# A change to a kernel

A Trainium2 kernel in raw Bass. Each change is traced through the code before it is run; then its result is given, and at the end why.

## The inputs

From the reference program:

~~~python
D_MODEL = 1024
BATCH = 1
SEQ = 256
DEPTH = 2
SC_GROUPS = 8
SC_WIDTH = 512
SC_WIDTH_CONV = 3
CF_GROUPS = 8
CF_WIDTH = 512
CF_WIDTH_CONV = 31
EV_IN = 3 * SC_WIDTH + 2 * CF_WIDTH
EV_OUT_IN = SC_WIDTH + CF_WIDTH
LRU_HEADS = 8
LRU_WIDTH = 512
LRU_BLOCK = LRU_WIDTH // LRU_HEADS
LRU_CONV = 4
LRU_C = 8.0
DIL_PATTERNS = ((128, 1), (512, 4), (2048, 16))
N_DIL_GROUPS = len(DIL_PATTERNS)
DIL_HEADS = 4
DIL_HEAD_DIM = 64
DIL_OUT = DIL_HEADS * DIL_HEAD_DIM
DIL_QKV = N_DIL_GROUPS * DIL_OUT
ATTN_BLOCK = 128
OD_IN = 2 * LRU_WIDTH + 3 * DIL_QKV
OD_OUT_IN = LRU_WIDTH + DIL_OUT
D_FF = 2816
FFN_CONV = 3
N_EVEN = (DEPTH + 1) // 2
N_ODD = DEPTH // 2
EPS = 1e-6
MIX_WIDTH = D_MODEL
POOL_WIDTH = MIX_WIDTH // 2
POOL_WINDOWS = (2, 4, 8, 16)
POOL_GROUPS = len(POOL_WINDOWS)
POOL_GC = POOL_WIDTH // POOL_GROUPS
N_HEADS = 4
QK_NOPE = 128
QK_ROPE = 64
V_HEAD = 128
QK_HEAD = QK_NOPE + QK_ROPE
MLA_WIDTH = N_HEADS * V_HEAD
Q_LORA = 384
KV_LORA = 256
Q_BLOCK = 128
def setup_inputs(seed=0):
    out = dict(first_inputs(seed))
    for name, value in second_inputs(seed + 1).items():
        if name != "x":
            out[name + "_2"] = value
    return out
def setup_inputs(seed=0):
    import zlib
    import numpy as np
    out = dict(_drawn_inputs(seed))
    spreads = {}
    factors = {'ev_cf_conv_b': 4.728,
     'ev_cf_ln_b': 8.0,
     'od_lru_conv_b': 3.863,
     'od_lru_ba': 32.679,
     'od_lru_bx': 8.0,
     'od_q_norm_g': 8.0,
     'od_k_norm_g': 8.0,
     'ffn_conv_b': 8.0,
     'ada_b_2': 6.86,
     'ffn1_norm_2': 8.0,
     'mix_norm_2': 6.043,
     'pool_scale_2': 6.293,
     'q_a_norm_2': 8.0,
     'kv_a_norm_2': 8.0,
     'ffn2_norm_2': 8.0}
    for name, (base, spread) in spreads.items():
        noise = np.random.default_rng([zlib.crc32(name.encode()), seed]).standard_normal(out[name].shape)
        drawn = base * np.exp(spread * noise) if base else spread * noise
        out[name] = __import__('jax').numpy.asarray(drawn.astype(out[name].dtype))
    for name, factor in factors.items():
        out[name] = (out[name] * factor).astype(out[name].dtype)
    return out
~~~

## The kernel

This version passes the check below. Parts that the changes do not touch are left out, as marked.

~~~python
from contextlib import ExitStack
import concourse.bass as bass
from concourse import mybir
F32 = mybir.dt.float32
F32R = mybir.dt.float32r
BF16 = mybir.dt.bfloat16
I32 = mybir.dt.int32
ALU = mybir.AluOpType
ACT = mybir.ActivationFunctionType
AX = mybir.AxisListType
P = 128
D = 1024
S = 256
KD = D // P
F = 2816
FB = 256
NFB = F // FB
# ... lines 18 to 24 left out
N_ADA = 18
# ... lines 26 to 80 left out
def const_layout():
    at = 0
# ... lines 83 to 87 left out
NCONST = const_layout()
NFIRST = 2 * P + 2
NSEL = 12 * 64
# ... lines 91 to 133 left out
class Steps:
    def __init__(self, eng, sem):
        self.eng, self.sem, self.n = eng, sem, 0
    def mark(self, ins):
        ins.then_inc(self.sem, 1)
        self.n += 1
        return self.n
    def wait(self, n):
        self.eng.wait_ge(self.sem, n)
    def link(self, ins):
        self.wait(self.mark(ins))
def stream():
    base, n = {}, 0
    for name, k in ([("ev_in", 10), ("ev_out", 4), ("ffn0", 33), ("od_in", 13), ("od_out", 4), ("ffn1", 33)]
                    + [(f"{s}{l}", k) for l in range(2) for s, k in
                       (("fa", 33), ("w_in", 5), ("q_b", 2), ("kv_b", 1), ("w_out", 4), ("fb", 33))]):
        base[name] = n
        n += k
    return base, n
U0, NUNITS = stream()
FFNS = ["ffn0", "ffn1", "fa0", "fb0", "fa1", "fb1"]
UNIT_SIZE = {}
for _l in range(2):
    UNIT_SIZE[U0[f"w_in{_l}"] + 2] = KD * 192
# ... lines 158 to 163 stand in the diff
OD_ORDER = list(range(13))
W_ORDER = [2, 3, 4, 0, 1]
FILL, _n = {}, 0
for _name, _k in ([("mix0", 4), ("y_ev", 4), ("ffn0", 4), ("mix1", 4), ("y_od", 3), ("ffn1", 4)]
                  + [(f"{_s}{_l}", _k) for _l in range(2) for _s, _k in
                     (("fa", 4), ("w", 4), ("cqn", 1), ("yw", 4), ("fb", 4))]):
# ... lines 170 to 172 left out
NORMS = ["mix0", "ffn0", "mix1", "ffn1", "fa0", "w0", "fb0", "fa1", "w1", "fb1", "final"]
# ... lines 174 to 177 left out
ADA_SUMS = {"ffn0": 4, "ffn1": 3, "fa0": 4, "fb0": 3, "fa1": 4}
ADA_GAP = {"od": 4, "fa0": 3, "w0": 4, "fa1": 3, "w1": 4}
AC_AT = {"ffn0": 0, "ffn1": 0, "fa0": 1536, "fb0": 0, "fa1": 1536}
ADA_FROM = dict(zip(ADA_GAP, ADA_SUMS))
# ... lines 182 to 198 left out
def build(nc, A, const, out):
    ctx = ExitStack()
    with ctx:
# ... lines 202 to 209 left out
        X = sb("X", [P, KD, S])
# ... lines 211 to 213 left out
        Z = sb("Z", [P, 6720])
        WK = sb("WK", [P, 4608])
# ... lines 216 to 225 left out
        AR = sb("AR", [P, D])
        PR = sb("PR", [P, (NPG - 1) * P + PG_ROWS[-1]])
        MOD = sb("MOD", [P, N_ADA * KD])
        CN = sb("CN", [P, NCONST])
        GM = sb("GM", [P, 6, KD])
        HG = sb("HG", [P, 4, KD])
        CA = sb("CA", [P, KD])
        SM = sb("SM", [P, 48])
# ... lines 234 to 236 left out
        RS = sb("RS", [P, 512])
# ... lines 238 to 240 left out
        PS = ctx.enter_context(nc.psum_tensor("PS", [P, 8, 512], F32))
        def bank(i, a=0, n=512, rows=slice(0, P)):
            return PS[rows, i, a:a + n]
        def banks(i, n):
            return PS[:, i:i + n, :].rearrange("p b c -> p (b c)")
        def cn(name, rows=P):
            a, n = CONST[name]
            return CN[0:rows, a:a + n]
        def pc(name, i=0, n=1):
            return PR[:, PCOL[name] + i:PCOL[name] + i + n]
# ... lines 251 to 259 left out
        mixn_in, const2_in, sel_in = sem("mixn_in"), sem("const2_in"), sem("sel_in")
# ... lines 261 to 286 left out
        fh_ready, fl_ready = sem("fh_ready"), sem("fl_ready")
        z_out = sem("z_out")
        o_done = sem("o_done")
        events = {}
        def ev(name):
            if name not in events:
# ... lines 293 to 299 stand in the diff
            for r, (b, heads) in enumerate(((0, (0, 1, 2, 3)), (1, (0, 1)), (1, (2, 3)))):
                nk = b + 1
                w = 3 * nk * P
                sc, va = [], []
                for i, h in enumerate(heads):
                    half = slice(64 * (h % 2), 64 * (h % 2) + 64)
# ... lines 306 to 313 stand in the diff
                            chain.append((v, (i * w) // P + g * nk + kb))
                    va.append((PS[half, 7, (h // 2) * P:(h // 2 + 1) * P], chain))
                sc.sort(key=lambda e: (e[0] // w) % 2)
                m = mask[:, :, P:2 * P] if b == 0 else mask
                out.append({"b": b, "heads": heads, "w": w, "s": 0, "ns": 3, "pt": 3, "o": 7, "scores": sc,
                            "values": va, "S": (r % 2) * 1536, "PT": 3072, "scale": 1.0,
                            "masks": [(0, 3 * nk * P, m)]})
            return out
        def latent_rounds():
            out = []
            for b in range(NB):
                nk = b + 1
                w = nk * P
                sc, va = [], []
                for h in range(QH):
                    half = slice(64 * (h % 2), 64 * (h % 2) + 64)
                    sc.append((h * w, [
                        (Z[:, ML["QN"] + h * S + b * P:][:, 0:P], Z[:, ML["KN"] + h * S:][:, 0:w]),
                        (Z[half, ML["QR"] + (h // 2) * S + b * P:ML["QR"] + (h // 2) * S + (b + 1) * P],
                         Z[half, ML["KR"]:ML["KR"] + w])]))
                    va.append((bank((0, 3)[b], h * P, P),
                               [(Z[:, ML["V"] + kb * 512 + h * P:][:, 0:P], h * nk + kb) for kb in range(nk)]))
                sc.sort(key=lambda e: (e[0] // w) % 2)
                out.append({"b": b, "heads": tuple(range(QH)), "w": w, "s": b, "ns": nk, "pt": 3 - 2 * b, "o": (0, 3)[b],
# ... lines 338 to 352 left out
        def _(sp):
# ... lines 354 to 374 left out
            def load_ffn(name, gate, up, down):
                n0 = U0[name]
                gate, up = (w.rearrange("(k p) n -> p k n", p=P) for w in (gate, up))
# ... lines 378 to 401 left out
            sp.dma_start(CN[:, NFIRST:], const[:, NFIRST:NCONST]).then_inc(const2_in, 16)
# ... lines 403 to 438 left out
        def _(pool):
# ... lines 440 to 447 left out
            def add_squares(name):
                v, sq = 4 * NORMS.index(name), cols(WK, 0, KD)
# ... lines 450 to 456 left out
                    for c in (2, 3):
                        pool.wait_ge(sq_ready, v + c + 1)
                        pool.tensor_tensor(sq[:, 2 * c, :], sq[:, 2 * c, :], sq[:, 2 * c + 1, :],
                                           ALU.add).then_inc(sq_sum, 1)
            for name in ("mix0", "ffn0", "mix1"):
                add_squares(name)
# ... lines 463 to 469 stand in the diff
            pool.dma_start(PW[:], A["pool_w_2"][1].rearrange("g c d -> c g d")).then_inc(aux_in[2], 16)
            for name in ("fb0", "fa1", "w1", "fb1", "final"):
                add_squares(name)
        @block.tensor
        def _(pe):
            mm = pe.matmul
            H, F = (HH, HL), (FH, FL)
            def raw_unit(n, dst, shift, first=None, between=None, narrow=P):
                w = weights(n, KD)
                rows = (P, narrow)
                width = RW if shift else S
                v = 4 * NORMS.index(first) if first else 0
                parts = (range(6), range(6, KD)) if first else (range(KD),)
                for part in parts:
                    for m in range(2):
                        for k in part:
                            if first and m == 0 and k % 2 == 0:
                                pe.wait_ge(hr_ready, v + k // 2 + 1)
                            for a in (0, 1):
                                mm(bank(dst + m, 0, width, slice(0, rows[m])), lhsT=w(a, k, m * P, rows[m]), rhs=XH[:, k, 0:width],
                                   start=k == 0 and a == 0, stop=False, skip_group_check=True)
                if first:
                    between()
                for part in parts:
                    for m in range(2):
                        for k in part:
                            if first and m == 0 and k % 2 == 0:
                                pe.wait_ge(lr_ready, v + k // 2 + 1)
                            last = mm(bank(dst + m, 0, S, slice(0, rows[m])), lhsT=w(0, k, m * P, rows[m]), rhs=XL[:, k, :],
                                      start=False, stop=k == KD - 1, skip_group_check=True)
                last.then_inc(w_used, 1)
            def product(dst, lhs, rhs, k_tiles, first=True, fill=None):
# ... lines 502 to 504 left out
                for i, (k, a, b) in enumerate(order):
                    if fill and k % 2 == 0 and a == 0:
                        pe.wait_ge((hh_ready, h_ready)[b], FILL[fill] + k // 2 + 1)
# ... lines 508 to 510 left out
            def paired(bk, lhs, k_tiles, fill=None):
                if fill:
                    for k in range(k_tiles):
                        if k % 2 == 0:
                            pe.wait_ge(hh_ready, FILL[fill] + k // 2 + 1)
# ... lines 516 to 518 left out
                    for k in range(k_tiles):
                        if k % 2 == 0:
                            pe.wait_ge(h_ready, FILL[fill] + k // 2 + 1)
# ... lines 522 to 529 left out
            def spin(n, bk=5):
                for _ in range(n):
                    mm(pairs(bank(bk), P), lhsT=ZB[:], rhs=over(ZB[:], 4), start=True, stop=True)
            def weights(n, k_tiles, off=0):
                pe.wait_ge(split_done, n + 1 + 6 * off)
                v = [w[:, n % SPL, 0:UNIT_SIZE.get(n, UNIT)].rearrange("p (k n) -> p k n", k=k_tiles)
                     for w in (wh, wl)]
                return lambda part, k, a, m: v[part][:, k, a:a + m]
            def ada_sum_rows(name, bk):
                n, at = ADA_GAP[name], AC_AT[ADA_FROM[name]]
                if ADA[name]:
                    pe.wait_ge(ada_out, ADA[name])
                pe.wait_ge(ada_sum, KD * (ADA[name] + n))
                for h in range(2):
                    for v in range(n):
                        last = mm(bank(bk + h, 0, 512, slice(0, 4)), lhsT=cn("pick")[:, 3 - v:7 - v],
                                  rhs=Z[:, at + v * D + 512 * h:at + v * D + 512 * h + 512], start=v == 0, stop=v == n - 1)
                last.then_inc(ada_rows, 1)
            def ada_turn(name, bk):
                pe.wait_ge(ada_taken, list(ADA_GAP).index(name) + 1)
                for t in range(KD):
                    last = pe.transpose(bank(bk, 4 * t, 4), AR[0:4, t * P:(t + 1) * P], cn("ident")[0:4, 0:4])
                last.then_inc(ada_used, 1)
            def norm(name):
                parts = (0, 4, 6) if name not in SUM_PARTS else (0, 4, 5, 6, 7)
                for i, t in enumerate(parts):
# ... lines 556 to 559 left out
                    last = mm(bank(7, 0, S), lhsT=cn("ones"), rhs=cols(WK, 0, KD)[:, t, :],
                              start=i == 0, stop=i == len(parts) - 1)
                last.then_inc(stat, 1)
            def project(n, bk, k_tiles=KD, fill=None, token=False, narrow=P):
                w = weights(n, k_tiles)
                for m in range(2):
                    if token:
                        last = product(bank(bk, m * S, S), lambda p, k: H[p][:, k, m * P:(m + 1) * P],
                                       lambda p, k: w(p, k, 0, 256), k_tiles)
                    else:
                        c = narrow if m else P
# ... lines 571 to 580 stand in the diff
                            last = mm(bank(bk, m * S, S), lhsT=w(a, k, m * P, P), rhs=H[b][:, k, :],
                                      start=m == 0 and k == 0 and i == 0, stop=False, skip_group_check=True)
                if second:
                    last.then_inc(w_used, 1)
            def ffn(f, name):
                n0, fb = U0[FFNS[f]], f * NFB
                shift = name not in ("ffn0", "ffn1")
                def wide(n, bk, off=0, fill=None):
                    w = weights(n, KD, off)
                    for m in range(2):
                        last = paired(bk + m, lambda p, k: w(p, k, m * P, P), KD, fill=None if m else fill)
                    last.then_inc(w_used, 1)
                def down(n, par, j, off=0, ends=False, begins=False):
                    w = weights(n, 2, off)
                    pe.wait_ge(fl_ready, j + (fb + 2))
                    rhs = lambda b, k: TF[b][:, k, :] if begins else F[b][par][:, k, :]
                    for m in range(KD):
                        for i, (k, a, b) in enumerate((k, a, b) for k in range(2) for a, b in ((0, 0), (0, 1), (1, 0))):
                            last = mm(bank(m // 2, (m % 2) * S, S), lhsT=w(a, k, m * P, P), rhs=rhs(b, k),
# ... lines 600 to 610 left out
                if name == "ffn1":
                    pe.wait_ge(ada_out, ADA["od"] + ADA_GAP["od"])
                pe.wait_ge(root, NORMS.index(name) + 1)
                raw_unit(n0 + 1, 6, shift)
                pe.wait_ge(g_sum, fb + 1)
                raw_unit(n0 + 2, 4, shift)
                pe.wait_ge(u_sum, fb + 1)
                raw_unit(n0 + 3, 6, shift)
                down(n0 + 4, 0, 0, begins=True)
                def block(j, b, off=0):
                    pe.wait_ge(g_sum, j + fb)
# ... lines 622 to 624 left out
                    pe.wait_ge(u_sum, j + fb)
# ... lines 626 to 631 left out
                if name in ADA_GAP:
                    pe.wait_ge(g_sum, fb + NFB)
# ... lines 634 to 673 left out
            pe.transpose(bank(4, 0, KD), AR[0:KD, 640:768], cn("ident")[0:KD, 0:KD]).then_inc(ev("mixn_turned"), 1)
# ... lines 675 to 718 left out
            project(U0["ev_out"] + 3, 3)
            ffn(0, "ffn0")
            def qk_stat(i):
                pe.wait_ge(z_out, 9 + 4 + i + 1)
                mm(bank(7, rows=slice(0, 12)), lhsT=cn("heads")[:, 10 - 2 * i:22 - 2 * i],
                   rhs=WK[:, (i % 2) * 512:(i % 2 + 1) * 512], start=i == 0, stop=i == 5).then_inc(ev("qk_stat"), 1)
            first_units(U0["od_in"], "mix1")
            for u in range(3, 13):
                pe.wait_ge(z_out, 9 + {3: 1, 4: 1, 5: 3, 6: 3}.get(u, u - 3))
                project(U0["od_in"] + u, (u - 3) % 4, fill="mix1" if u == 3 else None, token=u >= 10)
                if u == 3:
                    ada_sum_rows("od", 6)
                if u in (3, 4):
                    pe.wait_ge(aux_in[0], 16 * 16)
                    for t in (2 * u - 6, 2 * u - 5):
# ... lines 734 to 736 left out
                        mm(bank(4 + t % 2, 0, S), lhsT=PW[:, t, :], rhs=T[:, t, :], start=True, stop=True)
                        mm(bank(4 + t % 2, S, S), lhsT=PX[:, t, :], rhs=T[:, t, :], start=True,
                           stop=True).then_inc(ev("lru_gates"), 1)
                if u == 5:
                    ada_turn("od", 6)
                if 5 <= u <= 10:
                    qk_stat(u - 5)
                if u == 11:
                    pe.wait_ge(ev("lru_tanh"), 4)
                    pe.wait_ge(ada_out, ADA["od"] + ADA_GAP["od"])
                    pe.wait_ge(z_out, 20)
# ... lines 748 to 775 stand in the diff
                n0 = U0[f"w_in{l}"]
                raw_unit(n0, 5, True, first=f"w{l}", between=lambda: norm(f"w{l}"))
                raw_unit(n0 + 1, 0, True)
                raw_unit(n0 + 2, 2, True, narrow=64)
                for u in range(3, 5):
                    if u == 4:
                        pe.wait_ge(ev("mq_raw"), 3 * l + 1)
                    project(n0 + u, u + 1, fill=f"w{l}" if u == 3 else None)
                    if u == 3:
                        pe.wait_ge(ev("mq_sq"), 3 * l + 3)
                        for a, c, k in ((0, 0, 3), (3, S, 2)):
                            for t in range(k):
                                last = mm(bank(7, c, S), lhsT=cn("ones"), rhs=cols(WK, 0, 5)[:, a + t, :],
# ... lines 789 to 791 left out
                for i in range(2):
                    w = weights(U0[f"q_b{l}"] + i, 3)
# ... lines 794 to 802 left out
                w = weights(U0[f"kv_b{l}"], 2)
# ... lines 804 to 831 left out
                n0, fill = U0[f"w_out{l}"], f"yw{l}"
# ... lines 833 to 857 left out
        def _(act):
            A_ = act.activation
            act.dma_start(CN[:, 0:NFIRST], const[:, 0:NFIRST]).then_inc(const_in, 16)
            act.dma_start(AR[0:KD, 640:768], A["mix_norm_g"][0].rearrange("(t p) -> t p", p=P)).then_inc(mixn_in, 16)
            act.dma_start(RS[:, S:2 * S].bitcast(I32), A["positions_2"].to_broadcast([P, S])).then_inc(pos_in, 16)
# ... lines 863 to 871 left out
            def raw(name, c, gain, shift=None, after=None):
# ... lines 873 to 881 left out
                for i in {0: (0,), 1: (1,), 2: (), 3: (2, 3)}[c]:
                    A_(cols(WK, 0, KD)[:, 2 * i:2 * i + 2, :], X[:, 2 * i:2 * i + 2, :], ACT.Square).then_inc(sq_ready, 1)
            def ada_take(name, bk):
                act.wait_ge(ada_rows, list(ADA_GAP).index(name) + 1)
                A_(AR[0:4, :].rearrange("p (h c) -> p h c", h=2), PS[0:4, bk:bk + 2, :], ACT.Copy).then_inc(ada_taken, 1)
            def norm(name, shift=None, deferred=None):
# ... lines 888 to 892 left out
                def half(i):
# ... lines 894 to 902 left out
            def fill(chunks, ready):
                for c in chunks:
                    ready(c)
                    A_(HH[:, 2 * c:2 * c + 2, :], T[:, 2 * c:2 * c + 2, :], ACT.Copy).then_inc(hh_ready, 1)
            def out_units(n0, name, gain, shift=None):
                for u in range(4):
                    if u < 3:
                        hi(n0 + u + 3)
                    raw(name, u, gain, shift)
            def ffn(f, chain):
                n0, fb, conv = U0[FFNS[f]], f * NFB, f < 2
                def part(j, par, ng, nu, nd, off=0, mid=None):
                    C = WK[:, par * 512:(par + 1) * 512]
                    G = WK[:, 1024 + par * 512:1536 + par * 512]
                    E = WK[:, 2048 + par * 512:2560 + par * 512]
                    act.wait_ge(w_used, ng + 1 + 6 * off)
                    if not (isinstance(j, int) and j == 0):
                        act.wait_ge(f_ready, j + fb)
# ... lines 921 to 923 left out
                    if conv:
                        act.wait_ge(g_sum, j + (fb + 1))
# ... lines 926 to 932 left out
                    if conv:
                        act.wait_ge(g_tap, 4 * j + (4 * fb + 4))
                    else:
                        act.wait_ge(g_sum, j + (fb + 1))
# ... lines 937 to 944 left out
                    if not (isinstance(j, int) and j == 0):
                        act.wait_ge(fl_ready, j + fb)
                    if not start:
                        A_(pairs(G), PS[:, 6:8, S:], ACT.Copy).then_inc(u_copy, 1)
# ... lines 949 to 951 left out
                    act.wait_ge(f_ready, j + (fb + 2))
                    if isinstance(j, int) and j == 0:
                        A_(TF[0], pairs(G), ACT.Copy).then_inc(fh_ready, 1)
                    else:
                        A_(FP[par][:, 0:512], G, ACT.Copy).then_inc(fh_ready, 1)
# ... lines 957 to 994 left out
            first, second = norm("mix0")
            first()
            def diag(i):
# ... lines 998 to 1000 left out
                A_(DG[:, i % DIAGS, :], cn("ident"), ACT.Copy, scale=pc("cfw", 4 * k + t)).then_inc(ev("cf_diag"), 1)
            n0 = U0["ev_in"]
            for u in range(8):
# ... lines 1004 to 1023 left out
                if u == 5:
# ... lines 1025 to 1028 left out
                    A_(SM[:, 32:36], SM[:, 32:36], ACT.Exp, scale=-1.0).then_inc(ev("lam_exp"), 1)
# ... lines 1030 to 1038 left out
            def ready(c):
                if c < 2:
                    act.wait_ge(ev("y_sc"), 2 * c + 2)
                else:
                    act.wait_ge(ev("y_cf"), 2 * c - 2)
# ... lines 1044 to 1047 left out
            A_(CA[:], pc("c", 0, 8), ACT.Silu).then_inc(ev("silu_c"), 1)
            act.wait_ge(ev("ln_normed"), 1)
            for t in range(4):
                A_(T[:, 4 + t, :], cols(Z, EV["A"], 4)[:, t, :], ACT.Silu, scale=pc("lng", t),
                   bias=pc("lnb", t)).then_inc(ev("y_cf"), 1)
# ... lines 1053 to 1057 left out
            first, second = norm("mix1", deferred=U0["od_in"] + 2)
            n0 = U0["od_in"]
            def lru_tanh(t):
# ... lines 1061 to 1063 left out
                A_(WK[:, 1024 + t * S:1024 + (t + 1) * S], bank(b, S, S), ACT.Tanh, scale=0.5,
                   bias=SM[:, 4 + t:5 + t]).then_inc(ev("lru_tanh"), 1)
            def lru_decay(t):
                act.wait_ge(ev("lru_tanh"), t + 1)
                A_(T[:, 4 + t, :], T[:, 4 + t, :], ACT.Tanh, scale=SM[:, 8 + t:9 + t],
                   bias=SM[:, 8 + t:9 + t]).then_inc(ev("lru_decay"), 1)
            for u in range(13):
# ... lines 1071 to 1079 left out
                elif u < 4:
                    A_(Z[:, OD["G"] + 512 * (u - 2):][:, 0:512], b, ACT.Gelu_apprx_tanh).then_inc(z_out, 1)
                elif u < 10:
                    i = u - 4
                    if i == 0:
                        ada_take("od", 6)
                    A_(Z[:, OD["Q"] + 512 * i:][:, 0:512], b, ACT.Copy).then_inc(ev("qk_out"), 1)
# ... lines 1087 to 1089 left out
                else:
                    A_(cols(Z, OD["V"], 2, QKV)[:, :, 256 * (u - 10):256 * (u - 9)], pairs(b),
                       ACT.Copy).then_inc(z_out, 1)
                if u == 10:
                    act.wait_ge(ev("qk_stat"), 6)
                    A_(RT[0:12, :], bank(7, rows=slice(0, 12)), ACT.Sqrt, bias=cn("eps", 12)).then_inc(ev("qk_root"), 1)
# ... lines 1096 to 1105 left out
                    A_(WK[:, 2048:3072], T[:, 4:8, :].rearrange("p t s -> p (t s)"), ACT.Sqrt).then_inc(ev("lru_sqrt"), 1)
            rounds = dilated_rounds()
            exps, turned = softmax("dil", 0, rounds)
            def taken(r):
                rd = rounds[r]
                act.wait_ge(ev("dil_o"), r + 1)
                t = rd["heads"][0] // 2
# ... lines 1113 to 1118 stand in the diff
            taken(0)
            turned(1)
            exps(2)
# ... lines 1122 to 1133 stand in the diff
                m0 = 72 * l
                gain = lambda i: lambda t: GM[:, 3 * l + i, t:t + 1]
                for c in range(4):
                    if c == 2:
                        ada_take(f"fa{l}", 6)
                    raw(f"fa{l}", c, gain(0), 3 * l, after=U0[("ffn1", "fb0")[l]] + 33)
                ffn(2 + 2 * l, norm(f"fa{l}", shift=m0, deferred=U0[f"fa{l}"] + 2))
                for c in range(4):
                    raw(f"w{l}", c, gain(1), 3 * l + 1, after=U0[f"fa{l}"] + 33)
                first, second = norm(f"w{l}", shift=m0 + 24, deferred=U0[f"w_in{l}"] + 2)
                n0 = U0[f"w_in{l}"]
                for u in range(5):
                    act.wait_ge(w_used, n0 + u + 1)
                    b = bank(u + 1)
                    if u < 2:
# ... lines 1149 to 1155 left out
                        (first, second)[u]()
# ... lines 1157 to 1186 left out
                for b in range(NB):
                    A_(Z[:, ML["V"] + 512 * b:][:, 0:512], bank(5 + 2 * b), ACT.Copy).then_inc(ev("v_out"), 1)
# ... lines 1189 to 1195 left out
                def ready(c):
                    if c < 2:
                        act.wait_ge(ev("y_pool"), 4 * l + 2 * c + 2)
                    else:
                        act.wait_ge(ev("mla_taken"), 2 * l + 2)
# ... lines 1201 to 1219 left out
        def _(dve):
            own = Steps(dve, dv)
            tt, ts, stt = dve.tensor_tensor, dve.tensor_scalar, dve.scalar_tensor_tensor
            def lo(n, off=0):
                if n >= NUNITS:
                    return
                dve.wait_ge(hi_done, n + 1 + 6 * off)
                for dst, src in parts_of(n):
                    last = tt(dst(wl), src, dst(wh).bitcast(F32), ALU.subtract)
                last.then_inc(split_done, 1)
            def ada_read(name, bk=6):
                at, n = ADA[name], ADA_GAP[name]
                dve.wait_ge(ada_used, list(ADA_GAP).index(name) + 1)
                m = MOD[:, KD * at:KD * (at + n)].rearrange("p (v t) -> p v t", t=KD)
                tt(m, bank(bk, 0, 4 * KD).rearrange("p (t v) -> p v t", v=4)[:, 0:n, :], m, ALU.add).then_inc(ada_out, n)
            def raw_lo(name, c, gain):
                at = 4 * NORMS.index(name) + c + 1
                dve.wait_ge(hr_ready, at)
                dve.wait_ge(x_ready, at)
# ... lines 1239 to 1241 left out
            def norm(name, gain, shift=None, deferred=None, before=None):
# ... lines 1243 to 1256 left out
                def rest(c):
# ... lines 1258 to 1262 left out
                    else:
                        for t in (2 * c, 2 * c + 1):
                            last = stt(HL[:, t, :], T[:, t, :], MOD[:, shift + t:shift + t + 1],
# ... lines 1266 to 1271 left out
                def half(c):
# ... lines 1273 to 1276 left out
                return lambda: half(0), lambda: half(2)
            def fill(name, chunks, ready):
                for c in chunks:
                    ready(c)
                    dve.wait_ge(hh_ready, FILL[name] + c + 1)
                    tt(HL[:, 2 * c:2 * c + 2, :], T[:, 2 * c:2 * c + 2, :], HH[:, 2 * c:2 * c + 2, :].bitcast(F32),
                       ALU.subtract).then_inc(h_ready, 1)
            def residual(i, gate, bk):
                if gate is None:
                    x = X[:, 2 * i:2 * i + 2, :]
                    tt(x, pairs(bank(bk)), x, ALU.add).then_inc(x_ready, 1)
                    return
# ... lines 1289 to 1298 stand in the diff
                        lo(n0 + u + 3)
                    if u == 2:
                        raw_lo(name, 2, gain)
            def ada_step(at, at_z, off, k):
                step = KD * at + k
                dve.wait_ge(ada_in[k % ADA_RING], 16 * (step // ADA_RING + 1) + 16 * (KD // ADA_RING) * off)
# ... lines 1305 to 1307 left out
                else:
                    dve.wait_ge(ada_sum, KD * off + step)
                    ins = stt(total, w, CA[:, k:k + 1], total, ALU.mult, ALU.add)
                ins.then_inc(ada_sum, 1)
            def ffn(f, name, gain, gate=None, chain=None, at_end=None):
                n0, fb, conv = U0[FFNS[f]], f * NFB, f < 2
                fc = f * (NFB - 2) - 1
                sums = ADA_SUMS.get(FFNS[f], 0)
                def part(j, par, ng, nu, nd, off=0, ks=(), mid=None):
# ... lines 1317 to 1321 left out
                    G = WK[:, 1024 + par * 512:1024 + (par + 1) * 512]
                    E = WK[:, 2048 + par * 512:2560 + par * 512]
                    start = isinstance(j, int) and j < 2
                    if start:
                        dve.wait_ge(w_used, ng + 1)
                        ins = tt(pairs(E if conv else C), PS[:, 4:6, 0:S], over(RS[:, 0:S], 2), ALU.mult)
# ... lines 1328 to 1333 left out
                    if conv:
                        dve.wait_ge(g_first, j + (fb + 1))
                        for k in (1, 0):
                            d = 2 - k
                            for m in range(2):
                                w = PCOL[f"fcw{f}"] + k * 22 + m
                                if k == 0:
                                    dve.wait_ge(g_tap, 4 * j + (4 * fb + m + 1))
# ... lines 1342 to 1352 left out
                    else:
                        dve.wait_ge(u_copy, j + fc)
                        tt(pairs(G), PS[:, 6:8, 0:S], pairs(G), ALU.add).then_inc(u_sum, 1)
                    dve.wait_ge(g_act, j + (fb + 1))
                    dve.wait_ge(u_sum, j + (fb + 1))
# ... lines 1358 to 1362 left out
                    else:
                        tt(G, G, C, ALU.mult).then_inc(f_ready, 1)
# ... lines 1365 to 1368 left out
                    dve.wait_ge(fh_ready, j + (fb + 1))
                    if isinstance(j, int) and j == 0:
                        tt(TF[1], pairs(G), TF[0].bitcast(F32), ALU.subtract).then_inc(fl_ready, 1)
                    else:
                        tt(FP[par][:, 512:1024], G, FP[par][:, 0:512].bitcast(F32), ALU.subtract).then_inc(fl_ready, 1)
# ... lines 1374 to 1397 left out
            def attention(st, l, rounds):
                R = len(rounds)
                def masked(r):
                    rd = rounds[r]
                    n, w = len(rd["heads"]), rd["w"]
                    c = n * w
                    dve.wait_ge(ev(st + "_scores"), l * R + r + 1)
                    if r >= 2:
                        dve.wait_ge(ev(st + "_pt"), l * R + r - 1)
                    flat = banks(rd["s"], rd["ns"])[:, 0:c]
                    s = WK[:, rd["S"]:rd["S"] + c]
                    if st == "dil":
                        m = mask[:, :, P:2 * P] if rd["b"] == 0 else mask
                        kk = m.shape[2]
                        if rd["b"] == 0:
                            shape = lambda a: a.rearrange("p (h g k) -> p h g k", h=n, k=kk)
                            m = m.unsqueeze(1).to_broadcast([P, n, 3, kk])
                        else:
                            shape = lambda a: a.rearrange("p (h k) -> p h k", h=n)
                            m = cn("mask").unsqueeze(1).to_broadcast([P, n, 3 * kk])
                        ins = tt(shape(s), shape(flat), m, ALU.add)
                    else:
                        m = cn("cmask")[:, 2 * P - w:2 * P].unsqueeze(1).to_broadcast([P, n, w])
                        ins = tt(pairs(s, w), pairs(flat, w), m, ALU.add)
                    ins.then_inc(ev(st + "_masked"), 1)
                    dve.wait_ge(ev(st + "_masked"), l * R + r + 1)
                    c = 16 + 16 * (r % 2)
                    own.link(dve.tensor_reduce(SM[:, c:c + n], pairs(s, w), AX.X, ALU.max))
                    ts(SM[:, c + 4:c + 4 + n], SM[:, c:c + n], -rd["scale"], None, ALU.mult).then_inc(ev(st + "_max"), 1)
                def exps(r):
                    return sum(len(x["heads"]) for x in rounds) * l + sum(len(x["heads"]) for x in rounds[:r + 1])
                def probs(r):
                    rd = rounds[r]
                    n, w = len(rd["heads"]), rd["w"]
                    dve.wait_ge(ev(st + "_exp"), exps(r))
                    c = 16 + 16 * (r % 2)
                    own.link(dve.reciprocal(SM[:, c + 12:c + 12 + n], SM[:, c + 8:c + 8 + n]))
                    for i in range(n):
                        s = WK[:, rd["S"] + i * w:rd["S"] + (i + 1) * w]
                        last = ts(s, s, SM[:, c + 12 + i:c + 13 + i], None, ALU.mult)
                    last.then_inc(ev(st + "_probs"), 1)
                return masked, probs
            dve.memset(SM[:, 15:16], 0.0).then_inc(f_ready, 1)
            dve.memset(SM[:, 14:15], 0.0).then_inc(fl_ready, 1)
# ... lines 1442 to 1461 left out
            dve.tensor_copy(G0[:], bank(4, 0, KD)).then_inc(ev("mixn_out"), 1)
            for i in range(4):
                dve.wait_ge(ev("x_turned"), i + 1)
                dve.tensor_copy(X[:, 2 * i:2 * i + 2, :], pairs(bank(i))).then_inc(x_ready, 1)
# ... lines 1466 to 1470 left out
            first, second = norm("mix0", mixn0, before=1, deferred=2)
# ... lines 1472 to 1483 left out
            V = cols(Z, EV["V"], 4)
            own.mark(dve.memset(U[:, :, 0:30], 0.0))
            padded = own.mark(dve.memset(cols(Z, EV["P"], 4, 2 + S)[:, :, 0:2], 0.0))
            for u, dst in enumerate((Z[:, EV["A"]:EV["A"] + 512], WK[:, 0:512], Z[:, EV["A"] + 512:EV["A"] + 1024])):
                dve.wait_ge(w_used, n0 + u + 1)
                b = (0, 4, 2)[u]
                tt(pairs(dst), PS[:, b:b + 2, 0:S], over(RS[:, 0:S], 2), ALU.mult).then_inc(z_out, 1)
# ... lines 1491 to 1518 left out
            stt(e, lam, -1.0, lam, ALU.mult, ALU.max).then_inc(ev("lam_abs"), 1)
            def lru_cols():
# ... lines 1521 to 1532 left out
                ts(SM[:, 8:12], p, 2.0, None, ALU.mult).then_inc(ev("lru_cols"), 1)
# ... lines 1534 to 1556 left out
            for k in range(3):
                for t in range(4):
# ... lines 1559 to 1561 left out
                    else:
                        own.wait(marks[4 * (k - 1) + t])
                        marks.append(own.mark(stt(C[:, t, :], SP_[:, t, k:k + S], w, C[:, t, :], ALU.mult, ALU.add)))
# ... lines 1565 to 1568 left out
            for i in range(2):
                v = V[:, 2 * i:2 * i + 2, :]
# ... lines 1571 to 1573 left out
            stt(Dv, over(bank(7, 0, S), 4), -1.0 / CF, V, ALU.mult, ALU.add).then_inc(ev("ln_diff"), 1)
            def ready(c):
                if c < 2:
                    dve.wait_ge(ev("y_sc"), 2 * c + 2)
                else:
                    dve.wait_ge(ev("y_cf"), 2 * c - 2)
            fill("y_ev", (0, 1), ready)
            dve.wait_ge(ev("ln_diff"), 1)
            dve.wait_ge(ev("ln_root"), 1)
            own.link(dve.reciprocal(RS[:, 0:S], RT[:, 0:S]))
            tt(Dv, Dv, over(RS[:, 0:S], 4), ALU.mult).then_inc(ev("ln_normed"), 1)
            fill("y_ev", (2, 3), ready)
            ffnn0, mixn1, ffnn1 = lambda t: pc("ffnn0", t), lambda t: pc("mixn1", t), lambda t: pc("ffnn1", t)
            out_units(U0["ev_out"], "ffn0", ffnn0)
            chain = norm("ffn0", ffnn0, deferred=U0["ffn0"] + 2)
            dve.wait_ge(ev("silu_c"), 1)
            ffn(0, "mix1", mixn1, chain=chain)
# ... lines 1591 to 1596 stand in the diff
                dve.wait_ge(w_used, n0 + u + 1)
                b = (0, 4, 2)[u]
                tt(dst, PS[:, b:b + 2, 0:S], over(RS[:, 0:S], 2), ALU.mult).then_inc(z_out, 1)
                if u == 0:
                    first()
                    lo(n0 + 3)
                if u == 1:
                    second()
            lo(n0 + 4)
# ... lines 1606 to 1608 left out
            for k in range(4):
                for t in range(4):
                    w = pc("lcw", 4 * k + t)
                    if k == 0:
                        ins = ts(T[:, t, :], XP[:, t, 0:S], w, pc("lcb", t), ALU.mult, ALU.add)
                    else:
                        own.wait(marks[4 * (k - 1) + t])
                        ins = stt(T[:, t, :], XP[:, t, k:k + S], w, T[:, t, :], ALU.mult, ALU.add)
                    if k == 3:
                        ins.then_inc(ev("lru_xc"), 1)
                    else:
                        marks.append(own.mark(ins))
                if k == 1:
                    lo(n0 + 5)
            lo(n0 + 6)
            lo(n0 + 7)
            TP, XC = T[:, 4:8, :].rearrange("p t s -> p (t s)"), T[:, 0:4, :].rearrange("p t s -> p (t s)")
            TI, SQ, Q = WK[:, 1024:2048], WK[:, 2048:3072], WK[:, 3072:4096]
            lo(n0 + 8)
            dve.wait_ge(ev("lru_decay"), 4)
            own.link(ts(Q, TP, 1.0, None, ALU.add))
            own.link(dve.reciprocal(Q, Q))
            dve.wait_ge(ev("lru_xc"), 4)
            lo(n0 + 9)
            own.mark(stt(TI, TI, 1.0, XC, ALU.add, ALU.mult))
            dve.wait_ge(ev("lru_sqrt"), 1)
            own.link(tt(SQ, SQ, Q, ALU.mult))
            lo(n0 + 10)
            own.mark(tt(TI, TI, SQ, ALU.mult))
            own.link(ts(TP, Q, 2.0, -1.0, ALU.mult, ALU.add))
            lo(n0 + 11)
            for t in range(4):
                c = slice(t * S, (t + 1) * S)
                own.mark(dve.tensor_tensor_scan(SQ[:, c], TP[:, c], TI[:, c], 0.0, ALU.mult, ALU.add))
            lo(n0 + 12)
            dve.wait_ge(z_out, 13)
            own.wait(own.n)
            for t in range(4):
                tt(T[:, t, :], SQ[:, t * S:(t + 1) * S], cols(Z, OD["G"], 4)[:, t, :], ALU.mult).then_inc(ev("y_lru"), 1)
            ada_read("od")
            dve.wait_ge(ada_out, ADA["od"] + ADA_GAP["od"])
            gain_cols(0, 0)
            half_cols(0, 0)
            shift_cols(0, 0)
            shift_cols(0, 1)
            dve.wait_ge(ev("qk_root"), 1)
            dve.reciprocal(RS[0:12, :], RT[0:12, :]).then_inc(ev("qk_r"), 1)
            lo(n0 + 13)
# ... lines 1657 to 1680 stand in the diff
                m0 = 72 * l
                gain = lambda i: lambda t: GM[:, 3 * l + i, t:t + 1]
                half = lambda i: lambda t: HG[:, 2 * l + i, t:t + 1]
                chain = norm(f"fa{l}", gain(0), shift=m0, deferred=U0[f"fa{l}"] + 2, before=U0[f"fa{l}"] + 1)
                def at_end():
                    ada_read(f"fa{l}", 4)
# ... lines 1687 to 1691 left out
                ffn(2 + 2 * l, f"w{l}", gain(1), half(0), chain, at_end)
                first, second = norm(f"w{l}", gain(1), shift=m0 + 24, deferred=U0[f"w_in{l}"] + 2, before=U0[f"w_in{l}"] + 1)
                n0 = U0[f"w_in{l}"]
                for u in range(3):
                    dve.wait_ge(w_used, n0 + u + 1)
                    b = (5, 0, 2)[u]
                    if u < 2:
                        tt(pairs(Z[:, ML["C"] + 512 * u:][:, 0:512]), PS[:, b:b + 2, 0:S], over(RS[:, 0:S], 2), ALU.mult)
                        dve.tensor_reduce(BI[:, 2 * u:2 * u + 2], PS[:, b:b + 2, S:RW], AX.X, ALU.add).then_inc(ev("mq_raw"), 1)
                    else:
                        tt(Z[:, ML["C"] + 1024:][:, 0:S], bank(2, 0, S), RS[:, 0:S], ALU.mult)
                        tt(Z[0:64, ML["KX"]:ML["KX"] + S], PS[0:64, 3, 0:S], RS[0:64, 0:S], ALU.mult)
                        dve.tensor_reduce(BI[:, 4:5], bank(2, S, 2), AX.X, ALU.add)
                        dve.tensor_reduce(BI[0:64, 5:6], PS[0:64, 3, S:RW], AX.X, ALU.add).then_inc(ev("mq_raw"), 1)
                    if u == 0:
                        first()
                        lo(n0 + 3)
# ... lines 1709 to 1717 left out
                for t in range(5):
                    c, g = (0, pc(f"qa{l}", t)) if t < 3 else (S, pc(f"kva{l}", t - 3))
                    stt(ZC[:, t, :], ZC[:, t, :], g, RS[:, c:c + S], ALU.mult, ALU.mult).then_inc(ev("mq_normed"), 1)
# ... lines 1721 to 1754 left out
                own.mark(tt(pairs(t2), pairs(bank(6)), over(SIN[:], 2), ALU.mult))
                own.mark(tt(pairs(QR), pairs(QR), over(COS[:], 2), ALU.mult))
                own.mark(tt(WK[:, 512:768], bank(0, S, S), SIN[:], ALU.mult))
                own.link(tt(KR, bank(0, 0, S), COS[:], ALU.mult))
                own.mark(tt(QR, QR, t2, ALU.add))
# ... lines 1760 to 1762 left out
                lo(n0 + 10)
                dve.wait_ge(ev("pool_full"), l + 1)
                for g in range(4):
                    last = ts(T[:, g, :], bank(1 + g // 2, (g % 2) * S, S), pc(f"ps{l}", g), None, ALU.mult)
                    last.then_inc(ev("y_pool"), 1)
                rounds = latent_rounds()
                masked, probs = attention("mla", l, rounds)
                def ready(c):
                    if c < 2:
                        dve.wait_ge(ev("y_pool"), 4 * l + 2 * c + 2)
                    else:
                        dve.wait_ge(ev("mla_taken"), 2 * l + 2)
                masked(0)
                fill(f"yw{l}", (0, 1), ready)
                probs(0)
# ... lines 1778 to 1784 stand in the diff
                else:
                    ffn(5, "final", None, half(1), chain)
            norm("final", lambda t: pc("fin", t))
INS = ["x", "mix_norm_g", "ffn_norm_g", "ev_w_in", "ev_sc_conv_w", "ev_cf_conv_w", "ev_cf_conv_b", "ev_cf_ln_g",
       "ev_cf_ln_b", "ev_w_out", "od_w_in", "od_lru_conv_w", "od_lru_conv_b", "od_lru_wa", "od_lru_ba",
       "od_lru_wx", "od_lru_bx", "od_lru_lam", "od_q_norm_g", "od_k_norm_g", "od_w_out", "ffn_w_gate",
# ... lines 1791 to 1808 left out
~~~

## The check

Each version is built for the chip and then run in the instruction-level simulator with its race detector on. The run must end, and the outputs must be finite and agree with the reference within bounds. A version can fail by a data race, a semaphore race, a deadlock, NaN or inf, wrong values, a read of memory that it has not written, or a refusal by the build. The simulator fills memory that was never written with NaN and refuses most reads of bytes that still belong to an earlier tile. The race detector takes semaphore waits and drains, with what follows from them, as order. Queue order serves between TensorE's matmuls and transposes, except in the row-tile case below; on another engine it does not order a compute instruction's write after an earlier compute instruction's read, whatever the distance. It also counts as data races, when nothing orders them, two engines on one PSUM bank and 32-partition quadrant, reads included; two matmuls from different row tiles of one tiling mode into one bank and quadrant; and two Pool instructions in which different Q7 cores both read or both write the same 16 partitions, the cores being counted from each operand's start partition. A wait on an engine's compute instruction covers its earlier compute instructions. Most reads of SBUF or PSUM bytes last written under another tensor's name are refused, padding included.

## Change 1, to the kernel above

~~~diff
--- before.py
+++ after.py
@@ -158,6 +158,7 @@
     UNIT_SIZE[U0[f"q_b{_l}"]] = UNIT_SIZE[U0[f"q_b{_l}"] + 1] = 3 * 384
 for _i in range(4):
     UNIT_SIZE[U0["od_out"] + _i] = 6 * 256
+OD_OUT_BANK = [6, 0, 1, 2]
 QK_BANK = [4, 5, 6, 2, 7, 3]
 EV_ORDER = [6, 8, 7, 9, 0, 1, 2, 3, 4, 5]
 EV_BANK = {3: 0, 4: 1, 5: 6, 6: 4, 7: 5, 8: 2, 9: 3}
@@ -293,7 +294,7 @@
                 events[name] = sem("ev_" + name)
             return events[name]
         EV = {"U": 0, "V": 1144, "A": 2168, "B": 3192, "C": 4216, "P": 5240}
-        OD = {"Q": 0, "K": 1536, "V": 3072, "X": 4608, "G": 5644}
+        OD = {"Q": 0, "K": 1536, "V": 3072, "X": 4608, "G": 5644, "QO": 4608}
         ML = {"C": 0, "KX": 1280, "QN": 1536, "QR": 2560, "KN": 3072, "KR": 4096, "V": 4352, "U": 5632}
         def dilated_rounds():
             out = []
@@ -306,8 +307,8 @@
                     chain = []
                     for g in range(3):
                         c = (2 * g + h // 2) * S
-                        q = Z[half, OD["Q"] + c + b * P:OD["Q"] + c + (b + 1) * P]
-                        k = Z[half, OD["K"] + c:OD["K"] + c + nk * P]
+                        q = Z[:, OD[("Q", "QO")[h % 2]] + c + b * P:][:, 0:P]
+                        k = Z[:, OD["K"] + c:OD["K"] + c + nk * P]
                         sc.append((i * w + g * nk * P, [(q, k)]))
                         for kb in range(nk):
                             v = Z[:, OD["V"] + kb * QKV + (4 * g + h) * 64:][:, 0:64]
@@ -463,7 +464,12 @@
             pool.wait_ge(ev("lru_gates"), 4)
             pool.dma_start(PW[:], A["pool_w_2"][0].rearrange("g c d -> c g d")).then_inc(aux_in[1], 16)
             pool.wait_ge(ada_used, 1)
-            pool.dma_start(AR[0:12, 0:NSEL], const[0:12, NCONST:NCONST + NSEL]).then_inc(sel_in, 16)
+            pool.dma_start(AR[:, 0:NSEL], const[:, NCONST:NCONST + NSEL]).then_inc(sel_in, 16)
+            pool.wait_ge(ev("y_lru"), 4)
+            pool.memset(Z[0:64, OD["QO"]:OD["QO"] + 1536], 0.0).then_inc(ev("q_zero"), 1)
+            for i in range(3):
+                pool.wait_ge(ev("qk_odd"), i + 1)
+                pool.memset(Z[64:P, OD["Q"] + 512 * i:][:, 0:512], 0.0).then_inc(ev("q_zero"), 1)
             for name in ("ffn1", "fa0", "w0"):
                 add_squares(name)
             pool.wait_ge(ev("pool_full"), 1)
@@ -571,10 +577,10 @@
                         last = product(bank(bk, m * S, S, slice(0, c)), lambda p, k: w(p, k, m * P, c),
                                        lambda p, k: H[p][:, k, :], k_tiles, fill=None if m else fill)
                 last.then_inc(w_used, 1)
-            def half_unit(n, bk, fill, second):
-                w = weights(n, KD)
+            def half_unit(n, bk, fill, second, k_tiles=KD):
+                w = weights(n, k_tiles)
                 for m in range(2):
-                    for k in range(4 * second, 4 * second + 4):
+                    for k in range(4 * second, min(4 * second + 4, k_tiles)):
                         if m == 0 and k % 2 == 0:
                             pe.wait_ge(h_ready, FILL[fill] + k // 2 + 1)
                         for i, (a, b) in enumerate(((0, 0), (0, 1), (1, 0))):
@@ -748,28 +754,32 @@
                     pe.wait_ge(sel_in, 16)
                     pe.wait_ge(ev("qk_r"), 1)
                     for i, b in enumerate(QK_BANK):
-                        mm(bank(b), lhsT=AR[0:12, i * P:(i + 1) * P], rhs=RS[0:12, :], start=True,
+                        mm(bank(b), lhsT=AR[:, i * P:(i + 1) * P], rhs=RS[:], start=True,
                            stop=True).then_inc(ev("qk_wide"), 1)
             rounds = dilated_rounds()
             scores, turn, values = attend("dil", 0, rounds)
             pe.wait_ge(ev("qk_n"), 6)
+            pe.wait_ge(ev("q_zero"), 4)
             pe.wait_ge(z_out, 22)
+            od = U0["od_out"]
             scores(0)
-            spin(5, 6)
+            half_unit(od, 6, "y_od", False, 6)
             scores(1)
             turn(0)
             scores(2)
-            spin(4, 6)
+            spin(3, 7)
             values(0)
-            spin(3, 6)
             turn(1)
-            spin(4, 6)
+            pe.wait_ge(ev("dil_taken"), 1)
+            spin(4, 7)
             values(1)
             turn(2)
-            spin(4, 6)
+            pe.wait_ge(ev("dil_taken"), 2)
+            spin(4, 7)
             values(2)
-            for u in range(4):
-                project(U0["od_out"] + u, u, k_tiles=6, fill="y_od" if u == 0 else None)
+            half_unit(od, 6, "y_od", True, 6)
+            for u in range(1, 4):
+                project(od + u, OD_OUT_BANK[u], k_tiles=6)
             ffn(1, "ffn1")
             for l in range(2):
                 ffn(2 + 2 * l, f"fa{l}")
@@ -1113,6 +1123,12 @@
                 n = len(rd["heads"]) // 2
                 A_(T[:, 4 + t:4 + t + n, rd["b"] * P:(rd["b"] + 1) * P],
                    PS[:, 7, t * P:(t + n) * P].rearrange("p (t s) -> p t s", s=P), ACT.Copy).then_inc(ev("dil_taken"), 1)
+            def ready(c):
+                if c < 2:
+                    act.wait_ge(ev("y_lru"), 2 * c + 2)
+                else:
+                    act.wait_ge(ev("dil_taken"), 3)
+            fill((0, 1), ready)
             exps(0)
             turned(0)
             exps(1)
@@ -1122,12 +1138,7 @@
             taken(1)
             turned(2)
             taken(2)
-            def ready(c):
-                if c < 2:
-                    act.wait_ge(ev("y_lru"), 2 * c + 2)
-                else:
-                    act.wait_ge(ev("dil_taken"), 3)
-            fill(range(3), ready)
+            fill((2,), ready)
             out_units(U0["od_out"], "ffn1", lambda t: pc("ffnn1", t))
             ffn(1, norm("ffn1", deferred=U0["ffn1"] + 2))
             for l in range(2):
@@ -1289,10 +1300,10 @@
                 for t in (2 * i, 2 * i + 1):
                     last = stt(X[:, t, :], bank(bk, (t % 2) * S, S), gate(t), X[:, t, :], ALU.mult, ALU.add)
                 last.then_inc(x_ready, 1)
-            def out_units(n0, name, gain, gate=None, first=0):
+            def out_units(n0, name, gain, gate=None, at=range(4)):
                 for u in range(4):
                     dve.wait_ge(w_used, n0 + u + 1)
-                    residual(u, gate, first + u)
+                    residual(u, gate, at[u])
                     if 0 < u < 3:
                         raw_lo(name, u - 1, gain)
                     if u < 3:
@@ -1591,6 +1602,7 @@
             first, second = norm("mix1", mixn1, deferred=U0["od_in"] + 2, before=U0["od_in"] + 1)
             n0 = U0["od_in"]
             XP = cols(Z, OD["X"], 4, 3 + S)
+            own.mark(dve.memset(RS[:, S:2 * S], 0.0))
             own.mark(dve.memset(XP[:, :, 0:3], 0.0))
             dsts = XP[:, 0:2, 3:], XP[:, 2:4, 3:], pairs(Z[:, OD["G"]:OD["G"] + 512])
             for u, dst in enumerate(dsts):
@@ -1657,24 +1669,31 @@
             for i, b in enumerate(QK_BANK):
                 dve.wait_ge(ev("qk_wide"), i + 1)
                 z = Z[:, OD["Q"] + 512 * i:][:, 0:512]
-                stt(z, z, SM[:, 12:13] if i < 3 else pc("kng"), bank(b), ALU.mult, ALU.mult).then_inc(ev("qk_n"), 1)
+                if i < 3:
+                    stt(Z[64:P, OD["QO"] + 512 * i:][:, 0:512], z[64:P], SM[64:P, 12:13], bank(b, rows=slice(64, P)),
+                        ALU.mult, ALU.mult).then_inc(ev("qk_odd"), 1)
+                    stt(z[0:64], z[0:64], SM[0:64, 12:13], bank(b, rows=slice(0, 64)),
+                        ALU.mult, ALU.mult).then_inc(ev("qk_n"), 1)
+                else:
+                    stt(z, z, pc("kng"), bank(b), ALU.mult, ALU.mult).then_inc(ev("qk_n"), 1)
             lo(n0 + 14)
             rounds = dilated_rounds()
             masked, probs = attention("dil", 0, rounds)
-            masked(0)
-            lo(n0 + 15)
-            probs(0)
-            masked(1)
-            probs(1)
-            masked(2)
-            probs(2)
             def ready(c):
                 if c < 2:
                     dve.wait_ge(ev("y_lru"), 2 * c + 2)
                 else:
                     dve.wait_ge(ev("dil_taken"), 3)
-            fill("y_od", range(3), ready)
-            out_units(U0["od_out"], "ffn1", ffnn1)
+            fill("y_od", (0, 1), ready)
+            masked(0)
+            probs(0)
+            masked(1)
+            probs(1)
+            lo(n0 + 15)
+            masked(2)
+            probs(2)
+            fill("y_od", (2,), ready)
+            out_units(U0["od_out"], "ffn1", ffnn1, at=OD_OUT_BANK)
             chain = norm("ffn1", ffnn1, deferred=U0["ffn1"] + 2)
             ffn(1, "fa0", lambda t: GM[:, 0, t:t + 1], chain=chain)
             for l in range(2):
@@ -1778,7 +1797,7 @@
                 masked(1)
                 probs(1)
                 fill(f"yw{l}", (2, 3), ready)
-                out_units(U0[f"w_out{l}"], f"fb{l}", gain(2), lambda t: MOD[:, m0 + 40 + t:m0 + 41 + t], first=4)
+                out_units(U0[f"w_out{l}"], f"fb{l}", gain(2), lambda t: MOD[:, m0 + 40 + t:m0 + 41 + t], at=range(4, 8))
                 chain = norm(f"fb{l}", gain(2), shift=m0 + 48, deferred=U0[f"fb{l}"] + 2)
                 if l == 0:
                     ffn(3, "fa1", lambda t: GM[:, 3, t:t + 1], half(1), chain)
~~~

### Trace

1. The hunks in diff order.
   - `OD_OUT_BANK = [6, 0, 1, 2]` is added.
   - `OD["QO"] = 4608` is added in Z.
   - `dilated_rounds` takes 128-row q and k operands, with odd heads' q from QO.
   - Pool loads all rows of `AR[:, 0:NSEL]` and issues four memsets, with events `q_zero` and `qk_odd`.
   - `half_unit` takes `k_tiles`.
   - On PE, `qk_wide` becomes K=128, the spins move from bank 6 to 7, two `dil_taken` waits appear, and od_out unit 0 is split into halves on bank 6.
   - ACT fills y_od chunks 0 and 1 before `exps(0)`.
   - `out_units` takes a bank list.
   - `RS[:, S:2S]` gets a memset.
   - DVE splits the q normalisation by partition half, fills early and moves `lo(n0 + 15)`.
   - The `w_out` call passes `at=range(4, 8)`.

2. QO bytes. Do they hit live data? QO covers Z columns 4608 to 6143, inside the 6720 allocated. X (4608 to 5643) and part of G (5644 to 6667) overlap; V ends at 4608. XP is last read by the convolution and G by the four `y_lru` instructions, all on DVE. Pool waits `ev("y_lru"), 4`, which covers earlier DVE work, before zeroing rows 0-63. DVE writes rows 64-127 itself, and queue order does not protect its earlier G reads. But `dve.wait_ge(ada_out, ADA["od"] + ADA_GAP["od"])` needs the increment of `ada_read("od")`, issued after those reads; the `qk_r` to `qk_wide` round trip through PE orders them again. Closed twice.

3. Per-partition ownership of Q and QO. At i=0 DVE reads `z[64:P]`, writes QO rows 64-127 and raises `qk_odd` to 1; it then updates rows 0-63 of z in place. Pool, after `qk_odd` 1, zeroes rows 64-127 of Q columns 0-511. The rows are disjoint from DVE's second instruction. At i=2 the columns are 1024 to 1535, with `q_zero` reaching 4 in all. PE waits `qk_n` 6 and `q_zero` 4, so every byte of Q and QO is written and ordered. The SBUF inputs `z[64:P]` and `SM[64:P, 12:13]` share a start quadrant; the third operand is PSUM. Pool touches only SBUF.

4. Arithmetic of the scores. For h=1, g=2, c=(4+0)*256=1024: q is QO columns from 5632, rows 0-63 zero, times full K rows; only the odd head's 64 rows contribute. For h=2, c=1280, Q rows 64-127 are zero. The top column is 1280+256=1536. The products equal the old half-row ones.

5. Pool memsets and cores. The first uses rows 0-63 and the other three rows 64-127, in different bytes. Later `add_squares("ffn1")` waits on `sq_ready`, which follows attention and hence PE's `q_zero` wait. No unordered shared Pool range.

6. `qk_wide` with K=128. Could unwritten bytes reach PE? `RS[:, 0:S]` holds the mix1 reciprocal on all rows, used by `over(RS[:, 0:S], 2)`. `RS[:, S:2S]` is now zeroed, then `RS[0:12, :]` is overwritten with `qk_r`, which PE waits for. The `own.wait(own.n)` before `y_lru` includes the memset, so the overwrite is ordered after it. AR is filled on all rows by the DMA, waited through `sel_in`. The result needs rows 12-127 of the selection constant to be zero; the host lines that build it are left out.

7. The RS memset destroys the positions loaded into `RS[:, S:2*S]`. Is a reader still pending? The lines computing COS and SIN are left out. The old code already overwrote rows 0-11 of that half at `qk_r`, so the positions had to be consumed before then; the memset comes earlier, after ffn0. Nothing printed reads them between the two points. This stays a residual risk.

8. AR overwrite. `ada_used` 1 covers the od transposes of AR; `mixn_turned` is far earlier. The next AR writer, `ada_take("fa0", 6)`, waits for `ada_rows`, issued by PE after these matmuls. Closed.

9. Early fill. Does ACT overwrite HH while od_in still reads it? ACT's od_in loop consumes the units' banks from u=3 through u=12, after the last project; the loop head is left out, but copying V of u=12 needs that unit finished. DVE writes HL only after `hh_ready`, so it follows transitively. T[:, 0:4] is complete by `y_lru` 2 and 4. Counts: FILL["y_od"]+1, +2, then +3, with no other fill between.

10. `half_unit` on bank 6. The first call runs k=0..3, waiting `h_ready` +1 and +2; the second runs k=4,5, waiting +3. The start flag occurs only at m=0, k=0, i=0; per the PSUM page of the Trainium skill it clears the bits of the whole bank, so m=1's columns overwrite first and then accumulate. Between the halves, scores use banks 0-2, transposes 12*128/512=3 banks (3-5), values and spins bank 7. The QK use of bank 6 was closed by `qk_n` 6. `w_used` rises once, on the second half. Unit size 6*256 agrees.

11. Bank 7. Can a spin destroy untaken values? `spin(3, 7)` precedes `values(0)`, and `qk_n` 6 has drained the QK contents. Later spins follow `dil_taken` 1 and 2. ACT's order is exps(0), turned(0), exps(1), taken(0), turned(1), exps(2), taken(1), turned(2), taken(2). taken(0) needs only `values(0)`; taken(1) needs `values(1)`, issued before the second wait, and exps(2) needs `scores(2)`, issued earlier still. No cycle. Pool's wait on `qk_odd` depends on PE and `sel_in`, both issued before it.

12. Output units. Units 1 to 3 write banks 0, 1, 2. `masked(2)` has read those, as `turn(2)` needs `probs(2)`. DVE reads `at[u]` = 6, 0, 1, 2, matching. ffn1's use of bank 6 follows `root`, hence all residuals. `lo(n0 + 15)`, od_out unit 2, runs well before its project and requires only ACT's `hi`. `range(4, 8)` equals the old `first=4`.

13. Weighing. No race, cycle or wrong index was found. The riskiest new access is DVE's write to QO rows 64-127 over G, closed by the `ada_out` wait. What remains is on hidden lines: the zero rows of the selector and the last positions reader. The forecast is that it passes.

Verdict before the run: it passes the check (chance of passing: 80 in 100).

### Result

The version passed the check. It also gave the right result on a Trainium2 chip.

## Why change 1 passed

A near version failed with a data race:

~~~text
PsumBankConflict: PSUM bank conflict (core 0): PE WRITE(PS) and the earlier DVE READ(PS) both use PSUM bank 2, partitions 0-31, and nothing orders them: the earlier instruction is DVE instruction #475 and engine PE is only synchronized with DVE instructions through #468.
Prior Instruction I-11245 : DVE TensorTensor wait:S[ev_dil_pt]>=1 out=[dt.float32@WK_set:[[4608, 128], [1, 1536]]] in=[dt.float32@PS_set:[[4096, 128], [1, 1536]], dt.float32@CN_set+258:[[1759, 128], [0, 2], [1, 768]]] op=AluOpType.add  update:S[ev_dil_masked]++1
[cut]
~~~

From that version to this one:

~~~diff
--- before.py
+++ after.py
@@ -768,11 +768,13 @@
             turn(0)
             scores(2)
+            spin(3, 7)
             values(0)
-            spin(3, 2)
             turn(1)
-            spin(4, 2)
+            pe.wait_ge(ev("dil_taken"), 1)
+            spin(4, 7)
             values(1)
             turn(2)
-            spin(4, 2)
+            pe.wait_ge(ev("dil_taken"), 2)
+            spin(4, 7)
             values(2)
             half_unit(od, 6, "y_od", True, 6)
~~~

The tightest place is the spin filler matmuls among the attention rounds. Every dilated round has `"s": 0, "ns": 3`, so `scores(2)` leaves its results in banks 0 to 2 until `masked(2)` reads them. The near version spun in bank 2 after `scores(2)`.

Its message names that read: a DVE add waiting `ev_dil_pt`>=1, which is `masked(2)`, taking 1536 columns (banks 0 to 2). PE was synchronised only through #468, the read is #475. The PE write is likely `spin(3, 2)` or the `spin(4, 2)` before `values(1)`; the message does not name it.

This version spins in bank 7, which no score round uses. `spin(3, 7)` follows PE's wait for `qk_n` 6, whose DVE instructions drained bank 7's QK result. Later spins could overwrite values ACT still reads; `pe.wait_ge(ev("dil_taken"), 1)` and then 2 order them after `taken(0)` and `taken(1)`. A version with bank 7 but without those waits: not run.

The deciding rule is in the message and the PSUM page of the Trainium skill: two engines on one bank and 32-partition quadrant need an order.

The trace in hindsight. Step 11 decided it: bank 7 is drained before the first spin, and the `dil_taken` waits guard the later ones. Step 10 had already placed the scores in banks 0 to 2. The closing step instead picked the QO write over G as riskiest; that one is ordered too.

Step 6 rested on left-out lines for the selector's zero rows, step 7 for the last reader of the positions, and steps 9 and 12 on the hidden od_in loop head and `turn`. The passing check and the chip result show right values on the tested inputs, which settles the doubts of steps 6 and 7 there. Step 5 did not count Q7 cores; the `sq_ready` chain orders those writes only before the later `add_squares` calls.

To carry over. When filler matmuls are moved to another PSUM bank, list which engine still reads that bank at each filler's place in the queue, and find the wait that orders that read before the filler.
